# A change to a kernel

A Trainium2 kernel in raw Bass. Each change is traced through the code before it is run; then its result is given, and at the end why.

## The inputs

From the reference program:

~~~python
D_MODEL = 1024
BATCH = 1
SEQ = 512
DEPTH = 2
D_MIX = D_MODEL
N_DIRS = 2
DN_HEADS = 4
DN_DK = 128
DN_DV = 128
DN_KEY = DN_HEADS * DN_DK
DN_VAL = DN_HEADS * DN_DV
DN_CONV = 5
DN_CHUNK = 64
HY_WIDTH = D_MIX - DN_VAL
HY_ORDER = 2
HY_SHORT = 3
HY_EMB = 33
HY_FILTER_HIDDEN = 64
HY_DIRS = 2
HY_FAST_DECAY_PCT = 0.3
HY_SLOW_DECAY_PCT = 1.5
HY_DECAY_TARGET = 1e-2
D_FF = 2816
RMS_EPS = 1e-6
_O_Q = DN_KEY
_O_K = 2 * DN_KEY
_O_V = _O_K + DN_VAL
_O_Z = _O_V + DN_VAL
_O_B = _O_Z + N_DIRS * DN_HEADS
_O_A = _O_B + N_DIRS * DN_HEADS
D_IN = _O_A + 3 * HY_WIDTH
IN_SPLITS = (_O_Q, _O_K, _O_V, _O_Z, _O_B, _O_A)
N_MIXERS = 2
N_ATTN_LAYERS = (DEPTH + 1) // 2
N_POOL_LAYERS = DEPTH // 2
GRID_W = 64
EPS = 1e-6
HEAD_DIM = 64
N_HEADS = D_MODEL // HEAD_DIM
N_KV_HEADS = 4
GQA_GROUP = N_HEADS // N_KV_HEADS
Q_BLOCK = 128
ROPE_THETA = 10000.0
ROPE_PAIRS = HEAD_DIM // 4
QKV_DIM = (N_HEADS + 2 * N_KV_HEADS) * HEAD_DIM
POOL_WINDOWS = (2, 4, 8, 16)
MEM_LEN = 256
def setup_inputs(seed=0):
    out = dict(first_inputs(seed))
    for name, value in second_inputs(seed + 1).items():
        if name != "x":
            out[name + "_2"] = value
    return out
def setup_inputs(seed=0):
    import zlib
    import numpy as np
    out = dict(_drawn_inputs(seed))
    spreads = {}
    factors = {'ffn1_norm': 2.858,
     'dn_norm': 4.247,
     'hy_f_freq': 7.313,
     'hy_norm': 2.939,
     'ffn2_norm': 4.752,
     'attn_norm_2': 5.619,
     'attn_q_gain_2': 8.0,
     'attn_k_gain_2': 8.0,
     'xattn_norm_2': 7.494,
     'mem_norm_2': 5.213,
     'ffn_conv_b_2': 8.218,
     'pool_norm_2': 2.741,
     'pool_scale_2': 2.694,
     'ffn_norm_2': 3.156}
    for name, (base, spread) in spreads.items():
        noise = np.random.default_rng([zlib.crc32(name.encode()), seed]).standard_normal(out[name].shape)
        drawn = base * np.exp(spread * noise) if base else spread * noise
        out[name] = __import__('jax').numpy.asarray(drawn.astype(out[name].dtype))
    for name, factor in factors.items():
        out[name] = (out[name] * factor).astype(out[name].dtype)
    return out
~~~

## The kernel

This version passes the check below. Parts that the changes do not touch are left out, as marked.

~~~python
import math
from contextlib import ExitStack, contextmanager
import numpy as np
import concourse.bass as bass
from concourse import mybir
F32 = mybir.dt.float32
F32R = mybir.dt.float32r
ACT = mybir.ActivationFunctionType
ALU = mybir.AluOpType
AXIS = mybir.AxisListType
P = 128
T = 512
D = 1024
DEPTH = 2
KD = D // P
TT = T // P
# ... lines 17 to 21 left out
HY = 512
HYT = HY // P
ORDERS = 2
HY_CONV = 3
EMB = 33
HID = 64
# ... lines 28 to 32 left out
POOL_WINDOWS = (2, 4, 8, 16)
# ... lines 34 to 59 left out
    def sem(self, what):
        if what not in self.made:
            self.made[what] = self.sems.enter_context(self.nc.semaphore(f"{self.name}_{what}"))
        return self.made[what]
# ... lines 64 to 88 left out
    def sem(self, what):
        return self.stage.sem(self.prefix + what)
class Steps:
    def __init__(self, eng, sem):
        self.eng, self.sem, self.count, self.base = eng, sem, 0, 0
    def then_wait(self, ins):
        ins.then_inc(self.sem, 1)
        self.count += 1
        self.eng.wait_ge(self.sem, self.base + self.count)
    @contextmanager
    def loop(self, i, turns, per_turn):
        before, self.base, self.count = self.base + self.count, self.base + self.count + i * per_turn, 0
# ... lines 101 to 116 left out
class Early:
    def __init__(self, nc, ctx, m, name, src, first, slots=(0, 1), kind=None, ahead=AHEAD):
        self.nc, self.m, self.src, self.first, self.slots, self.kind = nc, m, src, first, slots, kind
# ... lines 120 to 123 left out
    def load(self, sp, S, turns=None):
# ... lines 125 to 132 left out
    def split_act(self, act, S, used=None, slot=0):
# ... lines 134 to 138 left out
    def split_dve(self, dve, S, slot=0):
# ... lines 140 to 143 left out
    def second_act(self, act, S, used=None):
        if self.kind in ("pairs", "rows"):
            self.split_act(act, S, used, 1)
    def second_dve(self, dve, S):
        if self.kind in ("pairs", "rows"):
            self.split_dve(dve, S, 1)
    def products(self, pe, S, mean=None):
# ... lines 151 to 164 left out
        elif self.kind == "rows":
# ... lines 166 to 181 left out
    def out_products(self, pe, S, slot, j, tiles=range(KD // 2, KD), start=True):
# ... lines 183 to 188 left out
class Ring:
# ... lines 190 to 195 left out
    def loads(self, sp, S, src, first, turns, base, width=UNIT):
# ... lines 197 to 201 left out
    def begin_act(self, act, nc, S):
        act.sem_inc(S.sem("w_hi0"), 1)
        if self.early.kind is not None:
            act.sem_inc(S.sem("w_hi1"), 1)
# ... lines 206 to 208 left out
    def begin_dve(self, dve, nc, S):
        dve.sem_inc(S.sem("w_split0"), 1)
        if self.early.kind is not None:
            dve.sem_inc(S.sem("w_split1"), 1)
        else:
            self.split_dve(dve, nc, S, 1, 0)
    def split_act(self, act, nc, S, slot, turn, width=UNIT):
# ... lines 216 to 218 left out
    def split_dve(self, dve, nc, S, slot, turn, width=UNIT):
# ... lines 220 to 225 left out
def square_dve(nc, m, steps, d, done=None):
    steps.then_wait(nc.vector.tensor_tensor(m.sq[:, :], m.x[:, d, :], m.x[:, d, :], ALU.mult))
    last = nc.vector.tensor_tensor(m.ssq[:, :], m.ssq[:, :], m.sq[:, :], ALU.add)
# ... lines 229 to 240 left out
def refine_rsqrt(nc, steps, y, root, square, tmp, eps=EPS):
    steps.then_wait(nc.vector.reciprocal(y, root))
    steps.then_wait(nc.vector.tensor_tensor(tmp, y, y, ALU.mult))
    steps.then_wait(nc.vector.scalar_tensor_tensor(tmp, square, eps, tmp, op0=ALU.add, op1=ALU.mult))
# ... lines 245 to 253 left out
def residual_dve(dve, nc, m, S, steps, d, psum, scale, gain, free=None):
# ... lines 255 to 257 left out
    if free is not None:
        dve.sem_inc(free, 1)
# ... lines 260 to 265 left out
def pair_pe(pe, nc, m, S, ring, i, base, x_tiles, first=None, free="pair_free", after=None, bank=0, slots=(0, 1)):
# ... lines 267 to 280 left out
def free_banks(dve, S, free="pair_free"):
    for slot in range(2):
        dve.sem_inc(S.sem(f"{free}{slot}"), 1)
# ... lines 284 to 339 left out
def gated_ffn(nc, m, early, name, w_pair, pair_first, w_down, down_first, scale, own_gain, gain, then, inner=None):
# ... lines 341 to 348 left out
    with Stage(nc, name) as S:
# ... lines 350 to 533 left out
        def _(dve):
# ... lines 535 to 537 left out
            for b in range(2):
                dve.sem_inc(S.sem(f"down_free{b}"), 1)
# ... lines 540 to 544 left out
            def gated_plain(slot, i):
# ... lines 546 to 550 left out
                dve.sem_inc(S.sem(f"banks_free{slot}"), 1)
# ... lines 552 to 669 left out
def conv_ffn(nc, m, early, name, w_pair, pair_first, w_down, down_first, scale, gain, then, conv_column):
# ... lines 671 to 673 left out
    with Stage(nc, name) as S:
# ... lines 675 to 749 left out
        def _(dve):
# ... lines 751 to 754 left out
            for b in range(2):
                dve.sem_inc(S.sem(f"down_free{b}"), 1)
            inverse_dve(dve, nc, m, S, steps)
            def turn(i, next_width):
                for slot in range(2):
# ... lines 760 to 769 left out
                    dve.sem_inc(S.sem(f"banks_free{slot}"), 1)
# ... lines 771 to 822 left out
        last = nc.tensor.matmul(m.bank[7][:, at + t:at + t + 1], ssq[:, t * P:(t + 1) * P], m.inv_d[:, 0:1],
                                start=True, stop=True)
# ... lines 825 to 830 left out
def rows_pe(pe, nc, m, S, ring, turn, banks, x_tile, tiles, waits=None, ahead=0):
    for slot in range(2):
        pe.wait_ge(S.sem(f"w_split{slot}"), turn + 1)
        for t, k4 in [(t, k4) for k4 in range(4) for t in range(tiles)] if slot == 0 else \
# ... lines 835 to 846 left out
            if k4 == 3:
                last.then_inc(S.sem(f"rows{slot}"), 1)
def attention(nc, m, io, early, gain, out_early, then):
# ... lines 850 to 864 left out
    with ExitStack() as ctx:
        o_region(nc, ctx, m, "a")
        with Stage(nc, "attn") as S:
# ... lines 868 to 883 left out
            ident = S.sb("ident", [P, P], F32R)
# ... lines 885 to 921 left out
            def _(pe):
                def rows(c, t, slot, first=0):
# ... lines 924 to 929 left out
                    last.then_inc(S.sem(f"rows{slot}"), 1)
# ... lines 931 to 933 left out
                for t in range(TT):
                    rows(0, t, 0, AHEAD_ROWS)
                weights_of(0, 1)
                for t in range(TT):
                    rows(0, t, 1)
                pe.wait_ge(S.sem("inverted"), 1)
                weights_of(1, 0)
                for t in range(TT):
                    rows(1, t, 0)
                weights_of(1, 1)
                for t in range(TT):
                    rows(1, t, 1)
                    if t == 1:
                        pe.wait_ge(S.sem("row_lo"), TT)
                        pe.wait_ge(S.sem("v_out"), TT)
                        for kv in range(A_KV):
                            for tt in range(TT):
                                src = k_rot[:, tt, kv, 0:2, :].rearrange("p two d -> p (two d)")
                                last = nc.tensor.matmul(m.bank[kv][:, tt * P:(tt + 1) * P], src, ident[:, :],
                                                        start=True, stop=True)
                            last.then_inc(S.sem("k_turned"), 1)
                for kv in range(A_KV):
                    pe.wait_ge(S.sem("k_moved"), kv + 1)
                    for tt in range(TT):
                        src = k_rot[:, tt, kv, 2:4, :].rearrange("p two d -> p (two d)")
                        last = nc.tensor.matmul(m.bank[kv][:, tt * P:(tt + 1) * P], src, ident[:, :],
# ... lines 960 to 962 left out
                for t in range(2):
                    pe.wait_ge(S.sem("k_moved"), A_KV + t + 1)
                    rows(2, t, 0)
                weights_of(2, 1)
                for t in range(2):
                    rows(2, t, 1)
                pe.wait_ge(S.sem("raw_out"), 1)
                rows(2, 2, 0)
                rows(2, 2, 1)
                def turn(h):
# ... lines 973 to 976 left out
                    for t in range(TT):
                        src = rot[:, h % 2, h // 2, t, :, :].rearrange("p two d -> p (two d)")
                        last = nc.tensor.matmul(m.bank[2][:, t * P:(t + 1) * P], src, ident[:, :], start=True, stop=True)
                    last.then_inc(S.sem("turned"), 1)
# ... lines 981 to 989 left out
                def turn_c(h):
# ... lines 991 to 993 left out
                    nc.tensor.transpose(m.bank[3][0:TT, 0:P], c_col[:, TT * h:TT * h + TT], m.ident[:, :])\
# ... lines 995 to 1017 left out
                for i in range(LAST):
                    if i + 1 < A_HEADS:
                        turn(i + 1)
                    for half in range(2):
# ... lines 1022 to 1028 left out
                        if i == 0:
                            if half == 0:
                                pe.wait_ge(S.sem("raw_out"), 2)
                            rows(2, 3, half)
# ... lines 1033 to 1037 left out
            def _(act):
# ... lines 1039 to 1078 left out
                nc.scalar.activation(ident[:, :], m.ident[:, :], ACT.Copy)
# ... lines 1080 to 1116 left out
                for i in range(LAST):
                    for half in range(2):
# ... lines 1119 to 1125 left out
                        if half == 0:
# ... lines 1127 to 1143 left out
                            if i in (A_HEADS, A_HEADS + 1):
                                slot = i - A_HEADS
                                out_early.split_act(act, S, (S.sem(f"rows{slot}"), 3 * TT), slot)
# ... lines 1147 to 1172 left out
            def _(dve):
# ... lines 1174 to 1256 left out
                def move_queries(h):
                    dve.wait_ge(S.sem("turned"), h + 1)
# ... lines 1259 to 1311 left out
def cross_attention(nc, m, io, i, early, gain, out_early, then):
# ... lines 1313 to 1315 left out
    with ExitStack() as ctx:
# ... lines 1317 to 1324 left out
        with Stage(nc, f"xproj{i}") as S:
# ... lines 1326 to 1352 left out
            def turned_bank(st):
                return m.bank[6 + st]
# ... lines 1355 to 1357 left out
            def _(pe):
# ... lines 1359 to 1399 left out
                def turn_weights(h):
# ... lines 1401 to 1405 left out
                    for st in range(MT):
                        for t in range(TT):
                            last = nc.tensor.transpose(turned_bank(st)[:, t * P:(t + 1) * P],
                                                       prob[:, h % 2, t, st * P:(st + 1) * P], m.ident[:, :])
                        last.then_inc(S.sem("turned"), 1)
# ... lines 1411 to 1451 left out
            def _(act):
# ... lines 1453 to 1457 left out
                def exponentials(h, halves=(0, 1)):
                    for half in halves:
                        act.wait_ge(S.sem("max_done"), 2 * h + half + 1)
                        if h >= 2:
                            act.wait_ge(S.sem("turned"), 2 * (h - 1))
# ... lines 1463 to 1466 left out
                def turned_out(h):
                    for st in range(MT):
                        act.wait_ge(S.sem("turned"), 2 * h + st + 1)
                        if h >= 2:
                            act.wait_ge(S.sem("o_done"), 2 * (h - 1))
                        nc.scalar.activation(prob_t[:, h % 2, st, :], turned_bank(st)[:, :], ACT.Copy)\
# ... lines 1473 to 1497 left out
                for c in range(2):
                    for slot in range(2):
                        act.wait_ge(S.sem(f"rows{slot}"), MT * (c + 1))
# ... lines 1501 to 1525 left out
            def _(dve):
# ... lines 1527 to 1546 left out
                nc.vector.tensor_tensor(m.diag[:, :, :], for_heads(m.ident[:, :], TT), over_heads(m.mem_rinv[:, 0:TT], P),
# ... lines 1548 to 1577 left out
                def turned_rests(h):
                    for st in range(MT):
                        dve.wait_ge(S.sem("turned_out"), 2 * h + st + 1)
                        nc.vector.tensor_tensor(prob_t_lo[:, h, st, :], turned_bank(st)[:, :],
# ... lines 1582 to 1643 left out
def pool_mixer(nc, m, io, i, early, gain, then):
    scale_column = column2(m, i, C2_SCALE)
    with Stage(nc, "pool") as S:
# ... lines 1647 to 1649 left out
        rows = S.sb("rows", [P, len(POOL_WINDOWS), TT, 2 * P])
# ... lines 1651 to 1657 left out
        def _(pe):
# ... lines 1659 to 1661 left out
            def windowed(g):
                pe.wait_ge(S.sem("scaled"), TT * (g + 1))
                pe.wait_ge(S.sem(f"band{g}"), 16)
                for j in range(2):
# ... lines 1666 to 1668 left out
                    for a, b, blocks in pool_segments():
                        for t in blocks:
                            at = a - (t * P - REACH)
                            last = nc.tensor.matmul(m.bank[4 + d % 3][:, a:b], rows[:, g, t, j * P:(j + 1) * P],
# ... lines 1673 to 1680 left out
            pe.sem_inc(S.sem("mapped"), 2)
# ... lines 1682 to 1689 left out
        def _(act):
            token_root_act(act, nc, m, S)
            act.wait_ge(S.sem("inverted"), 1)
            def scaled(g):
                act.wait_ge(S.sem("mapped"), g + 1)
                for t in range(TT):
                    nc.scalar.activation(rows[:, g, t, :], m.bank[2 * (g % 2) + t // 2][:, t % 2 * 2 * P:(t % 2 + 1) * 2 * P],
# ... lines 1697 to 1731 left out
def mixer_in(nc, m, early, io, L, qkv_t, z_t, hy_t, fold, hid, gates, taps):
    first = L * 14
    col = lambda at: m.cols[:, L * N_COLS + at:L * N_COLS + at + 1]
    with Stage(nc, f"mixin{L}") as S:
# ... lines 1736 to 1741 left out
        ba_t = place("ba_t", [16, T])
        sqs = place("sqs", [P, 4, T])
        feats, w1, w23, vec = place("feats", [EMB, T]), place("w1", [EMB, P]), place("w23", [HID, 2 * P]), place("vec", [P, 4])
# ... lines 1745 to 1747 left out
        half = T // 2
        folded = nc.alloc_sbuf_tensor_at(f"mixin{L}_folded", [P, 2, HYT, half], F32, offset=m.o_at)
        def bank_of(n):
            return m.bank[n % 4]
        @S.block.sync
        def _(sp):
            sp.dma_start(ba[:, :], io["w_ba"][L]).then_inc(S.sem("ba_loaded"), 16)
            for dst, src in ((feats[:, :], io["c_feats"]), (w1[:, :], io["hy_f_w1"][L]), (w23[:, :], io["hy_f_w23"][L]),
                             (vec[:, :], io["hy_f_vec"][L])):
# ... lines 1757 to 1770 stand in the diff
            values.pe = pe
            def pair(turn, first=None):
                def after(slot):
                    tile = 2 * (2 * turn + slot - 2)
                    if 0 <= tile < 2 * HEADS:
                        values.pe_squares(sqs, range(tile, tile + 2))
                pair_pe(pe, nc, m, S, ring, turn, 0, h_tile, first=first, after=after)
            def network(n):
                if n:
                    pe.wait_ge(S.sem("hidden"), n)
                    nc.tensor.matmul(m.bank[6][:, :], w23[:, (n - 1) * P:n * P], layer[0:HID, :], start=True, stop=True)\
# ... lines 1782 to 1795 left out
            for t in range(TT):
                last = nc.tensor.transpose(m.bank[5][:, t * 16:(t + 1) * 16], ba_t[:, t * P:(t + 1) * P],
                                           m.ident[0:16, 0:16])
            last.then_inc(S.sem("ba_turned"), 1)
# ... lines 1800 to 1804 left out
            network(1)
            pair(5)
            network(2)
            pair(6)
            pe.wait_ge(S.sem("sums_out"), 1)
            pe.wait_ge(S.sem("reduced"), 3)
            for n in range(4):
                pe.wait_ge(S.sem("folded_value"), n // 2 + 1)
                for c in range(HYT):
# ... lines 1814 to 1819 stand in the diff
            ring.begin_act(act, nc, S)
            root_act(act, nc, m, S)
            act.wait_ge(S.sem("ba_loaded"), 16)
            nc.scalar.activation(ba_hi[:, :], ba[:, :], ACT.Copy).then_inc(S.sem("ba_hi"), 1)
            def finish(n):
                if n < 12:
                    act.wait_ge(S.sem("convolved"), n + 1)
                    nc.scalar.activation(qkv_t[:, n, :], mid[:, n % 4, :], ACT.Silu).then_inc(S.sem("qkv_out"), 1)
                    if n < 2 * HEADS:
# ... lines 1829 to 1835 left out
            def sine(n):
# ... lines 1837 to 1839 left out
                else:
                    half = T // 2
                    nc.scalar.activation(hid[0:HID, :], arg[0:HID, :], ACT.Sin)
                    nc.scalar.activation(hid[HID:P, 1:half], arg[HID:P, half:T - 1], ACT.Sin)
                    nc.scalar.activation(hid[HID:P, half:T], arg[HID:P, 0:half], ACT.Sin)
# ... lines 1845 to 1876 left out
        def _(dve):
            steps = Steps(dve, S.sem("dve_steps"))
            values.dve = dve
            ring.begin_dve(dve, nc, S)
            free_banks(dve, S)
            inverse_dve(dve, nc, m, S, steps)
            dve.wait_ge(S.sem("ba_hi"), 1)
            nc.vector.tensor_tensor(ba_lo[:, :], ba[:, :], ba_hi[:, :].bitcast(F32), ALU.subtract)\
                .then_inc(S.sem("ba_split"), 1)
            def tap(dst, src, shift, weight):
# ... lines 1887 to 1893 stand in the diff
                    for i, (shift, w) in enumerate(((-2, 0), (-1, 1), (1, 3), (2, 4))):
                        last = tap(mid[:, n % 4, :], src, shift, col(C_DNCONV + DN_CONV * n + w))
                        if i < 3:
                            steps.then_wait(last)
                    last.then_inc(S.sem("convolved"), 1)
                elif n >= 16:
                    h = n - 16
                    dve.wait_ge(S.sem("mid_tap"), n - 3)
                    for shift, w in ((-1, 0), (1, 2)):
                        steps.then_wait(tap(hy_t[:, h, :], src, shift, col(C_HYCONV + HY_CONV * h + w)))
# ... lines 1904 to 1909 left out
                steps.then_wait(nc.vector.tensor_scalar(arg[:, :], m.bank[6][:, :], vec[:, n:n + 1], vec[:, 3:4],
                                                        ALU.add, ALU.mult))
                steps.then_wait(nc.vector.tensor_scalar(turns_[:, :], arg[:, :], 1 / (2 * math.pi), MAGIC, ALU.mult, ALU.add))
                steps.then_wait(nc.vector.tensor_scalar(turns_[:, :], turns_[:, :], -MAGIC, None, ALU.add))
                for part in (-TURN_HI, -TURN_LO):
                    steps.then_wait(nc.vector.scalar_tensor_tensor(arg[:, :], turns_[:, :], part, arg[:, :],
                                                                   op0=ALU.mult, op1=ALU.add))
                nc.vector.tensor_scalar(arg[:, :], arg[:, :], PI_BELOW, -PI_BELOW, ALU.min, ALU.max)\
                    .then_inc(S.sem("reduced"), 1)
# ... lines 1919 to 1924 stand in the diff
                    dve.wait_ge(S.sem("convolved"), min(n - 1, 12))
                nc.vector.tensor_tensor(dst, bank_of(n)[:, :], m.rb[:, :], ALU.mult).then_inc(S.sem("raw"), 1)
                if j:
                    dve.wait_ge(S.sem("raw"), n + 1)
                    dve.sem_inc(S.sem(f"pair_free{slot}"), 1)
                if n == 5:
                    dve.wait_ge(S.sem("ba_done"), 1)
                    nc.vector.tensor_tensor(ba_t[:, :], m.bank[4][0:16, :], m.rb[0:16, :], ALU.mult)\
                        .then_inc(S.sem("ba_out"), 1)
                if n in SINES:
# ... lines 1935 to 1942 stand in the diff
                        nc.vector.tensor_tensor(folded[:, i, :, :], hy_t[:, 0:HYT, 0:half],
                                                hy_t[:, 0:HYT, half:T][:, :, ::-1], op).then_inc(S.sem("folded_value"), 1)
                if n == 13:
                    values.dve_first(steps)
                if n == 14:
                    values.dve_lengths(steps)
                if n == 15:
# ... lines 1950 to 1956 stand in the diff
    N = 2 * HEADS * TT
    a, neg = gates.tmp[:, 0], gates.tmp[:, 1]
    def dve_first(steps):
        dtb = m.cols[:, L * N_COLS + C_DTB:L * N_COLS + C_DTB + 8].unsqueeze(1).broadcast_to([P, TT, 8])
        v.dve.wait_ge(S.sem("raw_gates"), 1)
        steps.then_wait(nc.vector.tensor_tensor(a, gates.raw[:, :, 8:16], dtb, ALU.add))
        steps.then_wait(nc.vector.tensor_scalar(neg, a, -1.0, None, ALU.mult))
        nc.vector.tensor_tensor(gates.tmp[:, 2], a, neg, ALU.min).then_inc(S.sem("minus_abs"), 1)
        v.dve.wait_ge(S.sem("minus_abs"), 1)
# ... lines 1966 to 1972 left out
        for to, beta in ((gates.beta_r, gates.beta), (gates.beta_r2, gates.beta_r)):
# ... lines 1974 to 1990 left out
    def act_raw(bank):
        v.act.wait_ge(S.sem("ba_turned"), 1)
# ... lines 1993 to 2042 left out
def delta_places(nc, m, L):
# ... lines 2044 to 2047 left out
    at = m.hy_at + TT * HY * 4
# ... lines 2049 to 2055 left out
def first_turn(nc, m, gates, made, qkv_t):
# ... lines 2057 to 2084 left out
        for l, b in enumerate(lanes):
            act.wait_ge(S.sem("gap_signs"), l + 1)
            nc.scalar.activation(b.across[:, :, :], b.across[:, :, :], ACT.Exp)
            nc.scalar.activation(b.down[:, :, :], b.down[:, :, :], ACT.Exp, scale=-1.0)
    def pe_keys(pe, S):
        for l, b in enumerate(lanes):
            pe.wait_ge(S.sem("gaps"), l + 1)
            for h in range(HEADS):
                k = qkv_t[:, HEADS + h, b.chunk * P:(b.chunk + 1) * P]
# ... lines 2094 to 2099 stand in the diff
        def placed(name, shape):
            at = (nc.sbuf_base + 31) // 32 * 32
            return S.sb(name, shape), at
        table = S.sb("dft", [P, DFT_COLS])
        spec, spec_at = placed("spec", [P, ORDERS, 2, TT, HY])
        w, fade = taps_from
        w_at, fade_at = m.w_raw_at, m.w_raw_at + UNIT * 4
        assert nc.sbuf_base <= m.w_raw_at
        def view(at, n, width):
# ... lines 2109 to 2114 left out
        size = 2 * TT * HY * 4
        both = over("both", [P, ORDERS, 2, TT, HY], m.o_at)
        prod = [over(f"prod{o}", [P, 2, TT, HY], m.o_at, o * size) for o in range(ORDERS)]
        rows = over("rows", [P, ORDERS, TT, HY], m.hy_at, HYT * T * 4)
        z = fold[:, :, :, :].rearrange("p a t c -> p (a t) c")
        skip = over("skip", [1, ORDERS * HY], spec_at)
        gates_back = over("gates_back", [P, 2 * HYT, half], spec_at, size + 2 * HYT * half * 4)
        tmp = over("tmp", [P, 4, HY], fade_at)
        odd_part = over("odd_part", [P, 2, HY], w_at)
# ... lines 2124 to 2130 stand in the diff
            for i in range(3):
                sp.dma_start(table[:, 2048 * i:2048 * (i + 1)], io["c_dft"][:, 2048 * i:2048 * (i + 1)])\
                    .then_inc(S.sem(f"dft{i}"), 16)
        @S.block.gpsimd
        def _(pool):
            nc.gpsimd.tensor_copy(gates_back[:, :, :], hy_t[:, HYT:3 * HYT, half:T][:, :, ::-1])\
# ... lines 2137 to 2156 stand in the diff
                        last = nc.tensor.matmul(bank[:, :], m.ident[0:1, :], skip[:, o * HY:(o + 1) * HY],
                                                start=False, stop=True)
                last.then_inc(S.sem("taps"), 1)
# ... lines 2160 to 2166 stand in the diff
                                                (lag_cos, lag_sin)[part][:, t, f * P:(f + 1) * P],
                                                both[:, o, part, t, :], start=(t % 2 == 0), stop=(t % 2 == 1))
                    last.then_inc(S.sem(("even_lags", "odd_lags")[odd]), 1)
            def forward(o, f):
                n = o * TT + f
                if n >= 2:
                    pe.wait_ge(S.sem("multiplied"), n - 1)
                for part, table_ in enumerate((plus, minus)):
                    for t in range(2):
                        last = nc.tensor.matmul(m.bank[4 + 2 * (n % 2) + part][:, :], table_[:, t, f * P:(f + 1) * P],
                                                fold[:, (part + ODD[f]) % 2, t, :], start=(t == 0), stop=(t == 1))
                last.then_inc(S.sem("forward"), 1)
            def backward(o, *tiles):
# ... lines 2180 to 2185 stand in the diff
                                pe.wait_ge(S.sem("multiplied"), o * TT + f + 1)
                            i = (part + ODD[f]) % 2
                            last = nc.tensor.matmul(m.bank[2 * t + part][:, :],
# ... lines 2189 to 2202 stand in the diff
            for k in range(4):
                if k == 0:
                    pe.wait_ge(S.sem("combined"), TT)
                if k == 2:
                    pe.wait_ge(S.sem("combined"), 2 * TT)
                spectrum(0, k)
            pe.wait_ge(S.sem("dft1"), 16)
            forward(0, 0)
            forward(0, 1)
            spectrum(1, 0)
            forward(0, 2)
            spectrum(1, 1)
# ... lines 2215 to 2221 stand in the diff
            for f in range(TT):
                if f == 1:
                    pe.wait_ge(S.sem("spectrum_out"), 8)
                forward(1, f)
            backward(1, 0)
            turn0.pe_spread(pe, S)
            backward(1, 1)
# ... lines 2229 to 2237 stand in the diff
                if n >= 2:
                    act.wait_ge(S.sem("spectrum_out"), n - 1)
                nc.scalar.activation(odd_lags[:, n % 2, :], lag_bank(n, 1)[:, :], ACT.Copy)\
                    .then_inc(S.sem("odd_out"), 1)
            odd_moved(0)
            odd_moved(1)
            for n in range(2, 7):
                odd_moved(n)
            for o in range(ORDERS):
                if o:
                    odd_moved(7)
                for t in range(2):
                    act.wait_ge(S.sem("convolved1"), 2 * o + t + 1)
                    if o:
                        act.wait_ge(S.sem("unfolded"), t + 1)
                    nc.scalar.activation(odd_part[:, t, :], m.bank[2 * t + 1][:, :], ACT.Copy)\
                        .then_inc(S.sem("odd_part"), 1)
            turn0.act_grown(act, S)
# ... lines 2256 to 2269 stand in the diff
                even, odd = lag_bank(n, 0)[:, :], odd_lags[:, n % 2, :]
                dve.wait_ge(S.sem("odd_out"), n + 1)
                dve.wait_ge(S.sem("even_lags"), n + 1)
                at_f, at_mirror = (spec[:, o, part, tile, :] for tile in (f, f + 2))
                nc.vector.tensor_tensor(at_f, even, odd, ALU.add)
                a, b = (even, odd) if part == 0 else (odd, even)
                nc.vector.tensor_tensor(at_mirror, a, b, ALU.subtract).then_inc(S.sem("spectrum_out"), 1)
            def multiply(o, f):
                n = o * TT + f
# ... lines 2279 to 2288 left out
            def gated(o, *tiles):
                for t in tiles or range(2):
# ... lines 2291 to 2297 left out
                    for i in range(2):
                        dst = tmp[:, 2 + i, :] if o == 0 else z[:, t + 2 * i, :]
                        last = nc.vector.tensor_tensor(dst, tmp[:, i, :], rows[:, o, t + 2 * i, :], ALU.mult)
# ... lines 2301 to 2312 left out
            dve.wait_ge(S.sem("spectrum_out"), 4)
            dve.wait_ge(S.sem("rows_out"), 8)
# ... lines 2315 to 2323 left out
            dve.wait_ge(S.sem("spectrum_out"), 8)
# ... lines 2325 to 2331 left out
def delta_rule(nc, m, L, z_t, qkv_t, hy_rows, gates, made, then):
    with Stage(nc, f"delta{L}", settle=True) as S:
        def over(name, at):
            return nc.alloc_sbuf_tensor_at(f"delta{L}_" + name, [P, HEADS, T], F32, offset=m.o_at + at)
        sqs, both = over("sqs", 0), over("both", KD * T * 4)
# ... lines 2337 to 2362 left out
        def sem(what, l):
            return S.sem(f"{what}{l}")
# ... lines 2365 to 2398 left out
        def _(pe):
# ... lines 2400 to 2408 left out
            def turn(bank, src, stop_sem):
                for h in range(HEADS):
                    last = nc.tensor.transpose(bank[:, h * P:(h + 1) * P], src[:, h, :], m.ident[:, :])
# ... lines 2412 to 2473 left out
            def hy_turned(c):
                pe.wait_ge(S.sem("hy_scaled"), TT)
                for t in range(TT):
                    last = nc.tensor.transpose(hy_bank[c][:, t * P:(t + 1) * P], hy_rows[:, t, c * P:(c + 1) * P],
                                               m.ident[:, :])
# ... lines 2479 to 2592 left out
        def _(act):
# ... lines 2594 to 2637 left out
            def squares(n):
                for l in range(DIRS):
                    wait("o_out", l, n)
                    nc.scalar.activation(sqs[:, :, tokens(chunk(l, n))], both[:, :, tokens(chunk(l, n))], ACT.Square)\
                        .then_inc(sem("squared", l), 1)
            def hy_root():
                act.wait_ge(S.sem("hy_summed"), TT)
                nc.scalar.activation(stat[:, 1, :], stat[:, 0, :], ACT.Sqrt, scale=1.0 / HY, bias=m.eps[:, 0:1])\
# ... lines 2646 to 2698 left out
        def _(dve):
# ... lines 2700 to 2760 left out
            def first_factor(n):
                for l, b in enumerate(lanes):
                    wait("x_moved", l, n)
                    nc.vector.tensor_tensor(b.p[0][:, :, :], for_heads(m.ident[:, :]), b.x[:, :, :], ALU.subtract)\
# ... lines 2765 to 2779 left out
            def state(n):
# ... lines 2781 to 2791 left out
                for l, b in enumerate(lanes):
                    wait("o_done", l, n)
                    o = both[:, :, tokens(chunk(l, n))]
# ... lines 2795 to 2799 left out
            def gated(n, l):
                wait("o_out", l, n)
                t = tokens(chunk(l, n))
                nc.vector.scalar_tensor_tensor(z_t[:, :, t], both[:, :, t], norm_weight, z_t[:, :, t],
# ... lines 2804 to 2811 left out
            def inverse(n):
# ... lines 2813 to 2815 left out
                for l in range(DIRS):
                    nc.vector.tensor_tensor(diag[l][:, :, :], for_heads(m.ident[:, :]),
# ... lines 2818 to 2829 left out
            def hy_inverse():
                dve.wait_ge(S.sem("hy_root"), 1)
                steps.then_wait(nc.vector.tensor_scalar(stat[:, 3, :], stat[:, 0, :], 1.0 / HY, None, ALU.mult))
                refine_rsqrt(nc, steps, stat[:, 2, :], stat[:, 1, :], stat[:, 3, :], m.rtmp[:, 8:8 + TT])
                dve.sem_inc(S.sem("hy_inverse"), 1)
# ... lines 2835 to 2888 left out
def persistent(nc, ctx):
# ... lines 2890 to 2911 left out
    m.ident = sb("ident", [P, P])
# ... lines 2913 to 2933 left out
    m.bank = [ctx.enter_context(nc.psum_tensor(f"bank{b}", [P, T], F32)) for b in range(8)]
# ... lines 2935 to 2942 left out
def begin(nc, m, io, gain, then):
    with Stage(nc, "begin") as S:
# ... lines 2945 to 2951 left out
        def _(sp):
# ... lines 2953 to 2962 left out
            sp.dma_start(m.ident[:, :], io["c_ident"]).then_inc(S.sem("consts"), 16)
# ... lines 2964 to 3043 left out
def final_norm(nc, m, name, which, out):
    with Stage(nc, name, settle=True) as S:
# ... lines 3046 to 3059 left out
        def _(dve):
            steps = Steps(dve, S.sem("dve_steps"))
            token_inverse_dve(dve, nc, m, S, steps)
            nc.vector.tensor_tensor(m.diag[:, :, :], for_heads(m.ident[:, :], TT), over_heads(m.rinv[:, 0:TT], P),
# ... lines 3064 to 3069 left out
def mixer(nc, m, io, L, early, gain, out_early, then):
    with ExitStack() as ctx:
# ... lines 3072 to 3077 left out
        gates.sum, gates.last, gates.to_end = sb("sum", [P, TT, 8]), sb("last", [P, TT, 8]), sb("to_end", [P, TT, 8])
# ... lines 3079 to 3085 left out
        with ExitStack() as inner:
# ... lines 3087 to 3089 left out
            fold = nc.alloc_sbuf_tensor_at(f"mix{L}_fold", [P, 2, 2, HY], F32, offset=m.hy_at)
            made = delta_places(nc, m, L)
            taps = (nc.alloc_sbuf_tensor_at(f"mix{L}_taps_w", [P, 2, ORDERS * HY], F32, offset=m.w_raw_at),
                    nc.alloc_sbuf_tensor_at(f"mix{L}_fade", [P, TT, HY], F32, offset=m.w_raw_at + UNIT * 4))
            mixer_in(nc, m, early, io, L, qkv_t, z_t, hy_t, fold, m.sq, gates, taps)
            hy_rows = hyena(nc, m, io, L, hy_t, fold, m.sq, taps, first_turn(nc, m, gates, made, qkv_t))
# ... lines 3096 to 3098 left out
def program(nc, io, out):
    with ExitStack() as ctx:
# ... lines 3101 to 3105 left out
        for L in range(DEPTH):
# ... lines 3107 to 3115 left out
            else:
                qkv = early("qkv", "w_qkv", 0, kind="rows")
# ... lines 3118 to 3156 left out
def _constants():
# ... lines 3158 to 3183 left out
    deltas = np.abs(np.linspace(math.log(1e-2) / 1.5, math.log(1e-2) / 0.3, HY, dtype=f32))
    fwd = np.exp(-t * deltas).astype(f32)
    c["c_fade"] = fwd[lags].reshape(TT, P, HY).transpose(1, 0, 2)
    c["c_back"] = np.tile(np.exp(deltas / f32(T - 1)), (HID, ORDERS)).astype(f32)
# ... lines 3188 to 3201 left out
def _layout(i):
    f32 = np.float32
    a = dict(_constants())
    both = range(DEPTH)
    a["x_t"] = _features(i["x"][0])
    a["mem_t"] = _features(i["mem_2"][0])
    a["w_gu1"] = np.concatenate([_gate_up(i["ffn1_w_gate"][l], i["ffn1_w_up"][l]) for l in both])
    a["w_gu2"] = np.concatenate([_gate_up(i["ffn2_w_gate"][l], i["ffn2_w_up"][l]) for l in both])
    a["w_gu3"] = np.concatenate([_gate_up(i["ffn_w_up_2"][l][:, :D_FF], i["ffn_w_up_2"][l][:, D_FF:]) for l in both])
    a["w_down1"] = np.concatenate([_halves(i["ffn1_w_down"][l]) for l in both])
    a["w_down2"] = np.concatenate([_halves(i["ffn2_w_down"][l]) for l in both])
    a["w_down3"] = np.concatenate([_halves(i["ffn_w_down_2"][l]) for l in both])
    w = i["w_in"]
    a["w_in"] = np.concatenate([_pairs(np.concatenate([w[l][:, :2048], w[l][:, 2064:]], 1)) for l in both])
    a["w_ba"] = np.stack([w[l][:, 2048:2064].reshape(KD, P, 16).transpose(1, 0, 2).reshape(P, KD * 16) for l in both])
    a["w_out"] = np.concatenate([_pairs(i["w_out"][l]) for l in both])
# ... lines 3218 to 3220 left out
    a["hy_f_wout"] = i["hy_f_wout"].reshape(DEPTH, HID, DIRS, ORDERS * HY).transpose(0, 2, 1, 3)
    a["hy_skip"] = i["hy_skip"].reshape(DEPTH, 1, ORDERS * HY)
    cols1 = np.concatenate([np.concatenate([
# ... lines 3224 to 3228 left out
        np.broadcast_to(i["dn_dt_bias"][l].reshape(1, 8), (P, 8))], 1) for l in both], 1)
    mix = (i["attn_norm_2"][0], i["pool_norm_2"][0])
    cols2 = np.concatenate([np.concatenate([
# ... lines 3232 to 3234 left out
        .reshape(4, 2, NF, P).transpose(3, 2, 1, 0).reshape(P, -1)], 1) for l in both], 1)
# ... lines 3236 to 3244 left out
    a["w_xattn"] = np.concatenate([x for l in both for x in (
        _pairs(i["xattn_w_q_2"][l]), _rows(i["xattn_w_kv_2"][l][:, D:]), _pairs(i["xattn_w_kv_2"][l][:, :D]))])
    a["w_xattn_o"] = np.concatenate([_pairs(i["xattn_w_o_2"][l]) for l in both])
# ... lines 3248 to 3254 left out
    io = {k: nc.dram_tensor("in_" + k, v.shape, F32, kind="ExternalInput").ap() for k, v in arrays.items()}
# ... lines 3256 to 3260 left out
~~~

## The check

Each version is built for the chip and then run in the instruction-level simulator with its race detector on. The run must end, and the outputs must be finite and agree with the reference within bounds. A version can fail by a data race, a semaphore race, a deadlock, NaN or inf, wrong values, a read of memory that it has not written, or a refusal by the build. The simulator fills memory that was never written with NaN and refuses most reads of bytes that still belong to an earlier tile. The race detector takes semaphore waits and drains, with what follows from them, as order. Queue order serves between TensorE's matmuls and transposes, except in the row-tile case below; on another engine it does not order a compute instruction's write after an earlier compute instruction's read, whatever the distance. It also counts as data races, when nothing orders them, two engines on one PSUM bank and 32-partition quadrant, reads included; two matmuls from different row tiles of one tiling mode into one bank and quadrant; and two Pool instructions in which different Q7 cores both read or both write the same 16 partitions, the cores being counted from each operand's start partition. A wait on an engine's compute instruction covers its earlier compute instructions. Most reads of SBUF or PSUM bytes last written under another tensor's name are refused, padding included.

## Change 1, to the kernel above

~~~diff
--- before.py
+++ after.py
@@ -1757,14 +1757,17 @@
                 sp.dma_start(dst, src).then_inc(S.sem("net_loaded"), 16)
             sp.dma_start(m.masks[:, :, :, :], io["c_masks"]).then_inc(S.sem("masks"), 16)
             ring.loads(sp, S, io["w_in"], first + 2, 6, 1)
+            sp.wait_ge(S.sem("ba_turned"), 1)
+            sp.dma_start(ba_t[0:1, :], io["hy_skip"][L][:, 0:HY]).then_inc(S.sem("skip_loaded"), 16)
             w, fade = taps
             sp.wait_ge(S.sem("w_split0"), 7)
             for dst, src in ((w[0:HID, 0, :], io["hy_f_wout"][L][0]), (w[HID:P, 0, :], io["hy_f_wout"][L][1]),
                              (w[0:HID, 1, :], io["hy_f_wout"][L][0]), (w[HID:P, 1, :], io["c_back"])):
                 sp.dma_start(dst, src).then_inc(S.sem("taps_loaded"), 16)
             sp.wait_ge(S.sem("w_split1"), 7)
-            sp.dma_start(fade[:, :, :], io["c_fade"]).then_inc(S.sem("taps_loaded"), 16)
-            sp.wait_ge(S.sem("taps_loaded"), 80)
+            sp.dma_start(fade[:, :, :], io["c_fade"]).then_inc(S.sem("fade_loaded"), 16)
+            sp.wait_ge(S.sem("taps_loaded"), 64)
+            sp.wait_ge(S.sem("fade_loaded"), 16)
         @S.block.tensor
         def _(pe):
             h_tile = lambda k: (m.h_hi[:, k, :], m.h_lo[:, k, :])
@@ -1814,6 +1817,9 @@
                     last = nc.tensor.transpose(m.bank[4 + n][:, c * P:(c + 1) * P],
                                                folded[:, n // 2, c, n % 2 * P:(n % 2 + 1) * P], m.ident[:, :])
                 last.then_inc(S.sem("value_turned"), 1)
+            pe.wait_ge(S.sem("w_ready"), 1)
+            pe.wait_ge(S.sem("skip_loaded"), 16)
+            first_tap(nc, m, hid, taps[0], ba_t[0:1, :])
         @S.block.scalar
         def _(act):
             values.act = act
@@ -1887,7 +1893,12 @@
                 a, b = max(0, -shift), T - max(0, shift)
                 return nc.vector.scalar_tensor_tensor(dst[:, a:b], src[:, a + shift:b + shift], weight, dst[:, a:b],
                                                       op0=ALU.mult, op1=ALU.add)
-            def taps(n):
+            def tap_weights():
+                w = taps[0]
+                dve.wait_ge(S.sem("taps_loaded"), 64)
+                steps.then_wait(nc.vector.tensor_tensor(w[HID:P, 0, :], w[HID:P, 0, :], w[HID:P, 1, :], ALU.mult))
+                nc.vector.tensor_scalar(w[HID:P, 1, :], w[HID:P, 0, :], -1.0, None, ALU.mult).then_inc(S.sem("w_ready"), 1)
+            def conv_taps(n):
                 src = raw[:, n % 2, :]
                 if n < 12:
                     dve.wait_ge(S.sem("mid_tap"), n + 1)
@@ -1919,6 +1930,9 @@
             nc.vector.memset(hid[HID:P, 0:1], 0.0)
             for n in range(28):
                 turn, slot, j = n // 4, n // 2 % 2, n % 2
+                if n == 27:
+                    conv_taps(26)
+                    tap_weights()
                 dve.wait_ge(S.sem(f"w_used{slot}" if j else f"tile_done{slot}"), turn + 1)
                 dst = z_t[:, n - 12, :] if 12 <= n < 16 else raw[:, n % 2, :]
                 if n >= 2:
@@ -1935,8 +1949,8 @@
                     reduce(SINES.index(n))
                 if n == 20:
                     values.dve_last(steps)
-                if n:
-                    taps(n - 1)
+                if 0 < n < 27:
+                    conv_taps(n - 1)
                 if n == 20:
                     dve.wait_ge(S.sem("qkv_out"), 12)
                     for i, op in enumerate((ALU.add, ALU.subtract)):
@@ -1950,7 +1964,7 @@
                     values.dve_softplus(steps)
                 if j and turn < 6:
                     ring.split_dve(dve, nc, S, slot, turn + 1)
-            taps(27)
+            conv_taps(27)
 def gate_values(nc, m, S, gates, L):
     v = Group()
     n = gates.norm
@@ -2094,6 +2108,14 @@
                 nc.tensor.matmul(b.ahead[:, h * P:(h + 1) * P], k, k, start=True, stop=True)
     v.dve_steps, v.dve_gaps, v.pe_spread, v.pe_keys, v.act_grown = dve_steps, dve_gaps, pe_spread, pe_keys, act_grown
     return v
+def tap_bank(m, n, i):
+    return m.bank[i if n == 0 else 6 - 2 * (n % 2) + i]
+def first_tap(nc, m, hid, w, skip):
+    for i in range(2):
+        out = tap_bank(m, 0, i)[:, :]
+        nc.tensor.matmul(out, hid[:, 0:P], w[:, i, 0:HY], start=True, stop=False)
+        nc.tensor.matmul(out, m.ident[0:1, :], skip, start=False, stop=True)
+TURNED = (4, 5, 8, 9, 6, 7, 10, 11)
 def hyena(nc, m, io, L, hy_t, fold, hid, taps_from, turn0):
     with Stage(nc, f"hyena{L}", settle=True) as S:
         half = T // 2
@@ -2124,7 +2146,9 @@
         odd_lags = m.normed
         SPEC = [(f, part) for f in range(2) for part in range(2)]
         def lag_bank(n, odd):
-            return m.bank[(4 if n == 7 else 0) + 2 * (n % 2) + odd]
+            return m.bank[(2 if n == 6 else 6 if n == 7 else 2 * (n % 2)) + odd]
+        def turned_bank(i):
+            return m.bank[2 + i % 6]
         @S.block.sync
         def _(sp):
             sp.dma_start(skip[:, :], io["hy_skip"][L]).then_inc(S.sem("skip_loaded"), 16)
@@ -2137,20 +2161,23 @@
                 .then_inc(S.sem("turned_back"), 1)
         @S.block.tensor
         def _(pe):
-            def turned(n):
+            def turned(i):
+                n = TURNED[i]
+                if i >= 6:
+                    pe.wait_ge(S.sem("rows_out"), i - 5)
                 for c in range(HYT):
                     if n % TT < 2:
                         src = hy_t[:, n // TT * HYT + c, n % TT * P:(n % TT + 1) * P]
                     else:
                         src = gates_back[:, (n // TT - 1) * HYT + c, (n % TT - 2) * P:(n % TT - 1) * P]
-                    last = nc.tensor.transpose(m.bank[n % 8][:, c * P:(c + 1) * P], src, m.ident[:, :])
+                    last = nc.tensor.transpose(turned_bank(i)[:, c * P:(c + 1) * P], src, m.ident[:, :])
                 last.then_inc(S.sem("rows_turned"), 1)
             def taps(n):
                 o, t = n // TT, n % TT
                 if n >= 2:
                     pe.wait_ge(S.sem("combined"), n - 1)
                 for i in range(2):
-                    bank = m.bank[4 + 2 * (n % 2) + i]
+                    bank = tap_bank(m, n, i)
                     last = nc.tensor.matmul(bank[:, :], hid[:, t * P:(t + 1) * P], w[:, i, o * HY:(o + 1) * HY],
                                             start=True, stop=(t != 0))
                     if t == 0:
@@ -2160,7 +2187,7 @@
             def spectrum(o, k):
                 n, (f, part) = 4 * o + k, SPEC[k]
                 if n >= 2:
-                    pe.wait_ge(S.sem("spectrum_out"), n - 1)
+                    pe.wait_ge(S.sem("spectrum_out"), n if n == 6 else n - 1)
                 for odd in (1, 0):
                     for t in (2 * odd, 2 * odd + 1):
                         last = nc.tensor.matmul(lag_bank(n, odd)[:, :],
@@ -2180,6 +2207,8 @@
                 for t in tiles or range(2):
                     if o:
                         pe.wait_ge(S.sem("unfolded"), t + 1)
+                    else:
+                        pe.wait_ge(S.sem("spectrum_out"), 7 if t else 5)
                     for part in (1, 0):
                         for f in range(TT):
                             if t == 0 and part == 1:
@@ -2189,14 +2218,16 @@
                                                     (plus_back, minus_back)[i][:, f, t * P:(t + 1) * P],
                                                     prod[o][:, i, f, :], start=(f == 0), stop=(f == TT - 1))
                         last.then_inc(S.sem(f"convolved{part}"), 1)
-            for n in range(TT, 3 * TT):
-                if n == 6:
+            pe.sem_inc(S.sem("taps"), 1)
+            for i in range(2 * TT):
+                if i == 4:
                     pe.wait_ge(S.sem("turned_back"), 1)
-                turned(n)
-            pe.wait_ge(S.sem("w_ready"), 1)
-            pe.wait_ge(S.sem("skip_loaded"), 16)
-            pe.wait_ge(S.sem("rows_out"), 4)
-            for n in range(2 * TT):
+                turned(i)
+            for n in range(1, 2 * TT):
+                if n <= 2:
+                    pe.wait_ge(S.sem("rows_out"), 2 * n + 2)
+                if n == TT:
+                    pe.wait_ge(S.sem("skip_loaded"), 16)
                 taps(n)
             pe.wait_ge(S.sem("dft0"), 16)
             pe.wait_ge(S.sem("rows_out"), 8)
@@ -2215,7 +2246,6 @@
             forward(0, 3)
             spectrum(1, 2)
             pe.wait_ge(S.sem("dft2"), 16)
-            pe.wait_ge(S.sem("spectrum_out"), 7)
             backward(0)
             spectrum(1, 3)
             pe.wait_ge(S.sem("folded"), 2)
@@ -2229,9 +2259,11 @@
             turn0.pe_keys(pe, S)
         @S.block.scalar
         def _(act):
-            for n in range(TT, 3 * TT):
-                act.wait_ge(S.sem("rows_turned"), n // TT * TT)
-                nc.scalar.activation(rows[:, n // TT - 1, n % TT, :], m.bank[n % 8][:, :], ACT.Copy)\
+            for i, n in enumerate(TURNED):
+                if i == 0:
+                    act.wait_ge(S.sem("turned_back"), 1)
+                act.wait_ge(S.sem("rows_turned"), max(4, i + 1))
+                nc.scalar.activation(rows[:, n // TT - 1, n % TT, :], turned_bank(i)[:, :], ACT.Copy)\
                     .then_inc(S.sem("rows_out"), 1)
             def odd_moved(n):
                 act.wait_ge(S.sem("odd_lags"), n + 1)
@@ -2256,14 +2288,11 @@
         @S.block.vector
         def _(dve):
             steps = Steps(dve, S.sem("dve_steps"))
-            steps.then_wait(nc.vector.tensor_tensor(w[HID:P, 0, :], w[HID:P, 0, :], w[HID:P, 1, :], ALU.mult))
-            nc.vector.tensor_scalar(w[HID:P, 1, :], w[HID:P, 0, :], -1.0, None, ALU.mult).then_inc(S.sem("w_ready"), 1)
             def combine(n):
                 o, t = n // TT, n % TT
                 dve.wait_ge(S.sem("taps"), n + 1)
                 for i in range(2):
-                    last = nc.vector.tensor_tensor(both[:, o, i, t, :], m.bank[4 + 2 * (n % 2) + i][:, :], fade[:, t, :],
-                                                   ALU.mult)
+                    last = nc.vector.tensor_tensor(both[:, o, i, t, :], tap_bank(m, n, i)[:, :], fade[:, t, :], ALU.mult)
                 last.then_inc(S.sem("combined"), 1)
             def spectrum(o, k):
                 n, (f, part) = 4 * o + k, SPEC[k]
~~~

### Trace

1. Hunks in order.
- SP in `mixer_in`: a skip row is loaded into `ba_t[0:1, :]` after `ba_turned`. The fade load gets its own semaphore, so `taps_loaded` ends at 64.
- PE in `mixer_in`: `first_tap` is added after the value transposes, with waits on `w_ready` and `skip_loaded`. It writes banks 0 and 1.
- DVE in `mixer_in`: `taps` becomes `conv_taps`, `tap_weights` is added, and `conv_taps(26)` with `tap_weights` moves to the head of n = 27.
- New globals: `tap_bank`, `first_tap` and `TURNED`.
- `hyena`: `lag_bank` is altered and `turned_bank` is banks 2..7, 2, 3. The turned order, the `rows_out` waits, `taps(1..7)`, the wait for spectrum n = 6 and the waits in `backward(0)` are altered. The ACT rows loop is altered. The DVE weight products are removed and `combine` reads `tap_bank`.

2. Names. The parameter `taps` of `mixer_in` is a tuple, and the old local `def taps` hid it in the DVE function. The rename leaves `taps[0]` as the tuple element in PE and DVE. Tile 26 is convolved once (head of 27, with `0 < n < 27` stopping at 25) and tile 27 once, at the end.

3. Skip row. `ba_t` is [16, 512] and the source slice is 512 wide. Is the overwrite ordered? DVE writes `ba_t` at n = 5, four PE transposes read it, and the last increments `ba_turned`. SP waits for 1, so the reads are over. PE waits for the full 16. The read uses the name the DMA wrote.
   `place` and its addresses are left out, so whether `folded` at `m.o_at` (8192 B, written at n = 20) meets `ba_t` cannot be read off. No printed line shows an overlap.

4. Weight load. SP needs `w_split0` at 7: one from `begin_dve` and one for each of turns 1..6. The slot 0 split of turn 6 is issued at n = 21 (turn 5, j = 1). DVE waits for `taps_loaded` 64 at n = 27, long after. Four DMAs of 16 give exactly 64, so the value means all have landed. SP's new `ba_turned` wait depends on n = 5 and on PE code before `pair(5)`, so no cycle arises.

5. `tap_weights`. The product writes `w[64:128, 0]` and is followed by `then_wait`. The negated copy then overwrites `w[64:128, 1]`, which the product had read. All SBUF inputs start at partition 64. `w_ready` rides on the last instruction.

6. `conv_taps(26)` before raw 27. It needs `mid_tap` 23: twelve from tiles 0..11 plus tiles 16..26. ACT can supply tile 26 from raw 26, issued in the trip before. The code shown makes nothing of tile 26 depend on tile 27.

7. `first_tap` banks. Tiles 24 and 25 use banks 0 and 1; tiles 26 and 27 use banks 2 and 3. DVE reads 24, 25 and 26 before `w_ready`, and a wait on an engine's compute instruction covers its earlier compute instructions. PE writes 0 and 1 while DVE may read bank 3, a different bank. The first matmul has `start=True` and the K = 1 product follows with `start=False`. By the Trainium skill's PSUM page the first clears the bits of its bank and writes, and the second adds. Operands are SBUF fp32 and both K = 1 operands start at partition 0.

8. `hid`. `first_tap` reads `hid[:, 0:P]` in the stage that writes it. The DVE memset of column 0 precedes `w_ready`. The ACT `Sin` writes have no increment of their own in the printed lines.
   Does something order them before PE? `reduced` 3 orders only their input. `w_ready` follows `mid_tap` 23, an ACT increment for tile 26, which covers every earlier ACT instruction. So the order holds if the last sine is issued before tile 26's middle tap. `SINES` and the ACT loop are left out. The printed part places `network(2)` before `pair(6)`, which fits a sine issued before tile 26 but does not prove it. This stays a residual risk.

9. Hand-over to `hyena`. `pe.sem_inc(S.sem("taps"), 1)` is a sequencer increment, which the Trainium skill's PSUM page says is no completion signal. The matmuls belong to the previous stage, however, and its end stands between. `pool_mixer` shows the form with `mapped`. Stage exit is left out. Later `taps` increments come from PE after it, so DVE's value 1 is met by this one first.

10. Turned rows. i = 0..3 turn n = 4, 5, 8, 9 from `hy_t` into banks 2..5. i = 4, 5 turn 6, 7 into banks 6, 7, and i = 6, 7 turn 10, 11 into banks 2, 3.
    `rows` lies over `hy_t` tiles 4..11 (offset `HYT * T * 4`, 16384 B). Could ACT overwrite a source? ACT first waits for `turned_back`, so Pool's reads are done, and for `rows_turned` 4, so all PE reads of `hy_t` are done. The rest reads `gates_back`. Reuse of banks 2 and 3 waits for `rows_out` 1 and 2. PE's i = 0..5 need nothing from ACT, so there is no cycle.

11. Taps. n = 1 uses banks 4, 5 after `rows_out` 4 (i = 2, 3 copied). n = 2 uses 6, 7 after 6 (i = 4, 5 copied). n = 3 waits for `combined` 2 and n = 7 for 6, so the ring of two pairs is safe. n = 4 reads `skip` after `skip_loaded`. `spec` overwrites `skip` only after spectra, which PE issues after all taps.
    Combine 0 may now run early: it reads banks 0 and 1 and writes `both` at `m.o_at`. The previous stage's transposes of `folded` there are finished. `fade` was waited for by SP before that stage ended.

12. Spectra. Banks are 0/1, 2/3, 0/1, 2/3, 0/1, 2/3, 2/3, 6/7. n = 0 needs combine 0 finished, and `combined` 4 gives it. n = 1 needs i = 6, 7 copied, and `rows_out` 8 gives it. n = 6 follows n = 5 in the same pair and waits for `spectrum_out` 6; each such output waited for `odd_out`, so ACT's read is covered.
    n = 7 takes banks 6 and 7 after `backward(0)`, whose waits reach `multiplied` 4.

13. `backward(0)`. t = 0 writes banks 0, 1 after `spectrum_out` 5 (n = 4 done). t = 1 writes 2, 3 after 7 (n = 6 done). The removed wait for 7 covered both, and each part now has its own. The old code reached 7 before `backward(0)`, so DVE and ACT needed no backward result for outputs 0..6. For n = 6, output 5 depends on work PE issued earlier, so the stronger wait closes no cycle.

14. Removed waits. `w_ready` and the DVE products left `hyena`, but both are finished in the earlier stage. The removed `rows_out` 4 is replaced by 4 and 6 at the taps.

15. Weighing. No certain fault follows from the printed lines. The riskiest new access is the in-stage read of `hid` by `first_tap`, closed through `mid_tap` 23 and `w_ready` if the last sine precedes tile 26 on ACT; a data race would be the first failure otherwise. Next is the unseen address of `ba_t`. The expectation is a pass.

Verdict before the run: it passes the check (chance of passing: 73 in 100).

### Result

The version passed the check. It also gave the right result on a Trainium2 chip.

## Why change 1 passed

A near version read memory that it had not written, or went out of bounds:

~~~text
RuntimeError: Attempt to read data for sbuf tensor mix0_hy_t (id: 65) accessed memory that's potentially conflicting with
  - hyena0_rows_3134 (line 2136, 
~~~

From that version to this one:

~~~diff
--- before.py
+++ after.py
@@ -2110,5 +2110,5 @@
     return v
 def tap_bank(m, n, i):
-    return m.bank[i if n == 0 else 4 + 2 * (n % 2) + i]
+    return m.bank[i if n == 0 else 6 - 2 * (n % 2) + i]
 def first_tap(nc, m, hid, w, skip):
     for i in range(2):
@@ -2149,5 +2149,5 @@
             return m.bank[(2 if n == 6 else 6 if n == 7 else 2 * (n % 2)) + odd]
         def turned_bank(i):
-            return m.bank[2 + i % 4]
+            return m.bank[2 + i % 6]
         @S.block.sync
         def _(sp):
@@ -2164,6 +2164,6 @@
             def turned(i):
                 n = TURNED[i]
-                if i >= 4:
-                    pe.wait_ge(S.sem("rows_out"), i - 3)
+                if i >= 6:
+                    pe.wait_ge(S.sem("rows_out"), i - 5)
                 for c in range(HYT):
                     if n % TT < 2:
@@ -2225,10 +2225,11 @@
                 turned(i)
             for n in range(1, 2 * TT):
-                if n == 2:
-                    pe.wait_ge(S.sem("rows_out"), 8)
+                if n <= 2:
+                    pe.wait_ge(S.sem("rows_out"), 2 * n + 2)
                 if n == TT:
                     pe.wait_ge(S.sem("skip_loaded"), 16)
                 taps(n)
             pe.wait_ge(S.sem("dft0"), 16)
+            pe.wait_ge(S.sem("rows_out"), 8)
             for k in range(4):
                 if k == 0:
@@ -2260,5 +2261,7 @@
         def _(act):
             for i, n in enumerate(TURNED):
-                act.wait_ge(S.sem("rows_turned"), i + 1)
+                if i == 0:
+                    act.wait_ge(S.sem("turned_back"), 1)
+                act.wait_ge(S.sem("rows_turned"), max(4, i + 1))
                 nc.scalar.activation(rows[:, n // TT - 1, n % TT, :], turned_bank(i)[:, :], ACT.Copy)\
                     .then_inc(S.sem("rows_out"), 1)
~~~

The riskiest place is `rows`, laid over `hy_t` at `HYT * T * 4` = 8192 B. That is the start of tile 4, and slot n - 4 of `rows` is exactly tile n. ACT's first copy (n = 4) therefore destroys tile 4. PE still reads tile 4 for i = 1 (n = 5, columns 128 to 255), and Pool reads the upper halves of tiles 4 to 11 into `gates_back`.

In the near version ACT waited only for `rows_turned` at `i + 1`, so one finished turn let the first copy go. The message reports a read of `mix0_hy_t` in bytes that conflict with `hyena0_rows`. The reader is not named: likely Pool's copy.

Here `act.wait_ge(S.sem("turned_back"), 1)` puts Pool's copy before every ACT write. `max(4, i + 1)` makes the first copy wait for i = 0 to 3 (n = 4, 5, 8, 9), the only turns that read `hy_t`. Turns i = 4 to 7 read `gates_back`. The earlier passing kernel turned n = 4 to 7 before its first copy, with `turned_back` waited for at n = 6.

The deciding rule is the check's: most reads of bytes last written under another tensor's name are refused. The overlap and the order come from the code.

The trace in hindsight. The forecast was right. Step 10 decided it: it asked whether ACT could overwrite a source and closed that with `turned_back` and `rows_turned` 4. One number there is false: "`HYT * T * 4`, 16384 B". With HYT = 4 and T = 512 the offset is 8192 B, and 16384 B is the size of `rows`; "tiles 4..11" is right. The other recounted bank numbers and semaphore values stand.

Step 8 rested on the left-out `SINES` and ACT loop, and step 3 on the left-out `place` addresses. The pass shows that the race detector found no race on `hid` and no refused read of `ba_t` in the simulator. The separate chip run gave the right result.

To carry over. When copies that land on top of their own source tensor are reordered or released earlier, list every engine that still reads the source and check that each copy waits for all of those reads that touch the bytes it overwrites, beyond the one that feeds it.
